# A change to a kernel

A Trainium2 kernel in raw Bass. Each change is traced through the code before it is run; then its result is given, and at the end why.

## The inputs

From the reference program:

~~~python
D_MODEL = 1024
BATCH = 1
SEQ = 512
DEPTH = 1
NSA_HEADS = 8
NSA_KV_GROUPS = 2
NSA_HEAD_DIM = 64
CMP_BLOCK = 32
CMP_STRIDE = 16
CMP_HIDDEN = 128
SEL_BLOCK = 64
SEL_TOPK = 8
WINDOW = 512
Q_BLOCK = 128
GLA_HEADS = 4
GLA_DK = 64
GLA_DV = 128
GLA_CHUNK = 64
GLA_LOWRANK = 16
GLA_TAU = 16.0
D_FF = 2816
EPS = 1e-6
NEG_INF = -1e30
FORCE = 1e9
NSA_Q_W = NSA_HEADS * NSA_HEAD_DIM
NSA_KV_W = NSA_KV_GROUPS * NSA_HEAD_DIM
GLA_K_W = GLA_HEADS * GLA_DK
GLA_V_W = GLA_HEADS * GLA_DV
D_MIX = NSA_Q_W + GLA_V_W
IN_SPLITS = (NSA_Q_W, NSA_KV_W, NSA_KV_W, NSA_KV_W, NSA_KV_W, NSA_KV_W, NSA_KV_W, NSA_HEADS * 3, GLA_K_W, GLA_K_W, GLA_V_W, GLA_V_W, GLA_LOWRANK)
D_IN_PROJ = sum(IN_SPLITS)
D_POOL = D_MODEL
POOL_GROUPS = 4
POOL_GROUP_DIM = D_POOL // POOL_GROUPS
POOL_WINDOWS = (2, 4, 8, 16)
D_MLSTM = D_MODEL
MLSTM_HEADS = 4
HEAD_DIM = D_MLSTM // MLSTM_HEADS
N_DIRS = 2
CONV_WIDTH = 5
CHUNK = 128
N_BRANCHES = 2
NEG_INIT = -1e30
_drawn_inputs = setup_inputs
def setup_inputs(seed=0):
    out = dict(first_inputs(seed))
    for name, value in second_inputs(seed + 1).items():
        if name != "x":
            out[name + "_2"] = value
    return out
def setup_inputs(seed=0):
    import zlib
    import numpy as np
    out = dict(_drawn_inputs(seed))
    spreads = {}
    factors = {'ffn1_norm': 3.915,
     'nsa_pe_k': 64.0,
     'nsa_pe_v': 32.961,
     'gla_norm': 21.793,
     'ffn2_norm': 5.996,
     'conv_qk_b_2': 8.0,
     'b_igate_2': 51.494,
     'nsa_w1_k': 5.354,
     'nsa_w2_k': 5.082}
    for name, (base, spread) in spreads.items():
        noise = np.random.default_rng([zlib.crc32(name.encode()), seed]).standard_normal(out[name].shape)
        drawn = base * np.exp(spread * noise) if base else spread * noise
        out[name] = __import__('jax').numpy.asarray(drawn.astype(out[name].dtype))
    for name, factor in factors.items():
        out[name] = (out[name] * factor).astype(out[name].dtype)
    return out
~~~

## The kernel

This version passes the check below. Parts that the changes do not touch are left out, as marked.

~~~python
from contextlib import ExitStack
import concourse.bass as bass
import numpy as np
from concourse import mybir
F32 = mybir.dt.float32
F32R = mybir.dt.float32r
I32 = mybir.dt.int32
ALU = mybir.AluOpType
ACT = mybir.ActivationFunctionType
AX = mybir.AxisListType
P = 128
T = 512
D = 1024
DC = D // P
TT = T // P
# ... lines 16 to 19 left out
NH, NG, DH = 8, 2, 64
HPG = NH // NG
CMP_BLOCK, CMP_STRIDE, CMP_HID = 32, 16, 128
NCMP = (T - CMP_BLOCK) // CMP_STRIDE + 1
NC32 = NCMP + 1
GH, GDK, GDV, GC = 4, 64, 128, 64
# ... lines 26 to 28 left out
VW = MD + 1
# ... lines 30 to 32 left out
MT_KC, MT_VC, MT_GATE, MT_GK, MT_GQ, MT_Q, MT_VS, MT_VW, MT_KS, MT_KW, MT_GR, MT_GV = (
    0, 1, 2, 3, 5, 7, 11, 12, 13, 14, 15, 19)
MTILES = 23
def kept(t):
    return t if t < MT_Q else t - HPG
RING = 3
POOL_ADDS = 4
PV_BANK = 4
# ... lines 41 to 47 stand in the diff
U_PROJ = U_FFN1 + FFN_UNITS
U_MIXOUT = U_PROJ + MTILES
U_FFN2 = U_MIXOUT + DC
V_UNITS = DC // 2
# ... lines 52 to 82 left out
        self.engine, self.sem, self.n, self.offset = engine, sem, 0, 0
# ... lines 84 to 88 left out
        self.offset, self.per, self.first = i * per, per, self.n
# ... lines 90 to 92 left out
def build(nc, dram, out):
    with ExitStack() as ctx:
        def sb(name, shape, dt=F32, scope=ctx):
            return scope.enter_context(nc.sbuf_tensor(name, shape, dt))
        def sem(name):
            return ctx.enter_context(nc.semaphore(name))
        ps = ctx.enter_context(nc.psum_tensor("ps", [P, 8, T], F32))
# ... lines 100 to 121 left out
        ident, ones = c_("ident"), c_("ones")
# ... lines 123 to 131 left out
        mixer = ExitStack()
        own = ExitStack()
        queries = sb("queries", [P, HPG, T], F32, own)
        own.close()
        o_hi = sb("o_hi", [P, HPG, T], F32R, mixer)
        own = ExitStack()
        cbias = sb("cbias", [P, TT * NH * NC32], F32, own)
        own.close()
        o_lo = sb("o_lo", [P, HPG, T], F32R, mixer)
        own = ExitStack()
        w1 = sb("w1", [P, 2, CMP_BLOCK // 2, CMP_HID], F32, own)
        own.close()
        pc_t = sb("pc_t", [P, NH, T], F32, mixer)
        third_t = pc_t[:, 4:4 + NG, :]
        gel_four, pc_t = pc_t[:, NG, 0:NG * HPG * NC32].rearrange("p (g n) -> p g n", g=NG), pc_t[:, 0:NG, :]
        own = ExitStack()
        gtmp = sb("gtmp", [P, 8, T], F32, own)
        own.close()
# ... lines 150 to 155 stand in the diff
        gel = sb("gel", [P, 2, NG * NC32], F32, mixer)
        kc_t = sb("kc_t", [P, NC32], F32, mixer)
# ... lines 158 to 165 stand in the diff
        state = sb("state", [P, 2, 2, GDV], F32, mixer)
        mixer.close()
        second = ExitStack()
        n_hi = sb("n_hi", [P, DC, T], F32R, second)
# ... lines 170 to 206 left out
        prob = scr[:, 0:2 * RING, :]
        def turned(m, g):
            return third_t[:, g, :] if m % 3 == 2 else prob_t[:, 2 * (m % 3) + g, :]
        def tile_(t):
            return proj[:, kept(t), :]
# ... lines 212 to 236 left out
        score_ready, neg_done, exp_done = sem("score_ready"), sem("neg_done"), sem("exp_done")
        prob_done, turn_ready, prob_t_done = sem("prob_done"), sem("turn_ready"), sem("prob_t_done")
        pv_done, oc_done = sem("pv_done"), sem("oc_done")
        o_hi_done, o_lo_done = sem("o_hi_done"), sem("o_lo_done")
# ... lines 241 to 243 left out
        kst_copied, gv_copied = sem("kst_copied"), sem("gv_copied")
        a_ready, a_done, a_used, i_used = sem("a_ready"), sem("a_done"), sem("a_used"), sem("i_used")
        add_ready, state_done = sem("add_ready"), sem("state_done")
        gsq_done, grms_done = sem("gsq_done"), sem("grms_done")
        grstd_done, o_copied, go_scaled = sem("grstd_done"), sem("o_copied"), sem("go_scaled")
        rl_done = sem("rl_done")
# ... lines 250 to 268 left out
        down_done = sem("down_done")
        silu_done = sem("silu_done")
        hid_done, hid_hi_done, hid_lo_done = sem("hid_done"), sem("hid_hi_done"), sem("hid_lo_done")
        x_done = sem("x_done")
# ... lines 273 to 281 stand in the diff
        row_args, row_exp = sem("row_args"), sem("row_exp")
        edge_done, edge_exp = sem("edge_done"), sem("edge_exp")
        tokrow_ready, tokrow_done = sem("tokrow_ready"), sem("tokrow_done")
        ev_done = sem("ev_done")
# ... lines 286 to 366 left out
        def _(pool):
# ... lines 368 to 382 left out
            for tt in range(TT):
                own = o_tok[:, tt, :].rearrange("p (h d) -> p h d", h=GH)
                pool.wait_ge(o_copied, tt + 1)
# ... lines 386 to 392 left out
            for n in range(POOL_ADDS):
                pool.wait_ge(sum_done, n + 1)
                nc.gpsimd.tensor_tensor(sum_piece(n), sum_piece(n), x_piece(n), ALU.add).then_inc(x_out_pool, 1)
        @block.tensor
        def _(pe):
# ... lines 398 to 448 left out
            def spread_columns(bank, columns):
                for q in range(TT):
                    mm = nc.tensor.matmul(ps[:, bank, q * P:(q + 1) * P], columns[:, q:q + 1].to_broadcast([P, P]),
                                          ident, start=True, stop=True)
# ... lines 453 to 575 left out
            def compressed_heads():
                pe.wait_ge(gate_done, 1)
                pe.wait_ge(gel_done, 2 + NG)
# ... lines 579 to 592 left out
            def compressed_scores():
                pe.wait_ge(proj_done, 2 + MT_Q + HPG)
# ... lines 595 to 604 left out
            def turn_values():
                for b, t in enumerate((MT_VS, MT_VW)):
                    pe.wait_ge(proj_done, 2 + t + 1)
                    for tt in range(TT):
                        at = slice(tt * P, (tt + 1) * P)
                        mm = nc.tensor.transpose(ps[:, 4 + b, at], tile_(t)[:, at], ident)
                    mm.then_inc(tok_ready, 1)
            def turn_compressed():
                pe.wait_ge(cprob_done, 1)
                pe.wait_ge(tok_done, 2)
                for g in range(NG):
                    for qt in range(TT):
                        four = c_score[:, qt, g * HPG:(g + 1) * HPG, :].rearrange("p h n -> p (h n)")
                        mm = nc.tensor.transpose(ps[:, 4 + g, qt * P:(qt + 1) * P], four, ident)
                    mm.then_inc(cmp_pe, 1)
            def turn_linear_values(h):
                pe.wait_ge(proj_done, 2 + MT_GV + h + 1)
                for tt in range(TT):
# ... lines 623 to 662 stand in the diff
                                                  pc_t[r, g, :], start=False, stop=True, skip_group_check=True)
# ... lines 664 to 679 stand in the diff
                        at = n % 2 * 2 * GDV + m * GDV
                        mm = nc.tensor.matmul(ps[r, ADD_BANK, at:at + GDV],
                                              kst_tok[ck, tt, m * P + half * GDK:m * P + (half + 1) * GDK],
                                              gv_tok[ck, tt, h * GDV:(h + 1) * GDV], start=True, stop=True,
                                              skip_group_check=True)
# ... lines 685 to 690 stand in the diff
                                              gv_tok[:, tt, h * GDV:(h + 1) * GDV], start=(m == 0), stop=False, skip_group_check=True)
                    mm.then_inc(i_used, 1)
                def linear_inter(n):
                    if n:
                        pe.wait_ge(state_done, n)
                        for h, m, half in HEADS_OF:
                            r = slice(half * GDK, (half + 1) * GDK)
                            ck, at = slice(n % 2 * GC, (n % 2 + 1) * GC), O_AT + m * P
                            mm = nc.tensor.matmul(ps[ck, HALF_BANK + half, at:at + P], q_in[r, m, n * GC:(n + 1) * GC],
                                                  state[r, m, n % 2, :], start=False, stop=False,
                                                  skip_group_check=True)
                        mm.then_inc(a_used, 1)
                def linear_turn(tt):
                    pe.wait_ge(go_scaled, tt + 1)
                    if tt == TT - 1:
                        pe.wait_ge(go_done, 1)
                    for h, m, half in HEADS_OF:
# ... lines 708 to 749 stand in the diff
                def __getitem__(self, at):
                    return (self.first if at[1] < HPG else self.second)[at]
            def to_stream(u0, n, hi, lo, ready):
                def two(i, chunks=None):
                    for j in range(2):
                        pe.wait_ge(x_done, DC * n + 2 * i + j - 1)
                        tile_unit(unit(u0 + j, 2, i), 2 + j, hi, lo, chunks if j == 0 else None, first=HPG)
# ... lines 757 to 798 left out
            def mlstm(h, units=True, core=True):
# ... lines 800 to 834 left out
                def step(n):
# ... lines 836 to 967 left out
        def _(act):
            def head(un):
                u, turn, slot = un
                act.wait_ge(raw_full[slot], 16 * (turn + 1))
                act.wait_ge(unit_done, u - 1)
                nc.scalar.activation(w_hi[:, slot, :], w_raw[:, slot, :], ACT.Copy).then_inc(w_hi_done, 1)
# ... lines 974 to 984 left out
            def raw_head(n, c, gain):
# ... lines 986 to 989 left out
                nc.scalar.activation(h_hi[:, c, :], x[:, c, :], ACT.Copy, scale=weight(gain, c)).then_inc(raw_hi_done, 1)
            def root(n):
                act.wait_ge(ssq_done, n + 1)
                nc.scalar.activation(r_col[:, :], ps[:, 0, 0:TT], ACT.Sqrt, scale=1.0 / D, bias=c_("eps")).then_inc(rms_done, 1)
            def root_row(n):
                act.wait_ge(spread_done, n + 1)
                nc.scalar.activation(r_row[:, :], ps[:, 6 if n == 3 else 1, :], ACT.Copy).then_inc(r_row_done, 1)
            def root_of_both():
                act.wait_ge(ssq_done, 4)
                nc.scalar.activation(x_col[:, :], ps[:, 5, 0:TT], ACT.Sqrt, scale=1.0 / D, bias=c_("eps")).then_inc(rms_done, 1)
                act.wait_ge(mean_done, 1)
                nc.scalar.activation(r_col[:, :], g_col[:, 0:TT], ACT.Sqrt, scale=1.0 / D, bias=c_("eps")).then_inc(rms_done, 1)
            def stream_head(c):
                act.wait_ge(hn_done, c + 1)
                nc.scalar.activation(n_hi[:, c, :], ps[:, STREAM_BANKS[c % 2], :], ACT.Copy).then_inc(hn_hi_done, 1)
            def ffn(u0, n, norm_of, gain):
                def pair(i, first=False):
                    for f in range(2):
# ... lines 1008 to 1019 left out
                        nc.scalar.activation(hid_hi[:, bass.ds(2 * i + f, 1), :].rearrange("p a t -> p (a t)"),
                                             hid[:, f, :], ACT.Copy).then_inc(hid_hi_done, 1)
# ... lines 1022 to 1044 left out
            def project():
# ... lines 1046 to 1056 left out
                def linear_gate(u):
                    act.wait_ge(proj_done, 2 + u + 1)
                    nc.scalar.activation(tile_(u), tile_(u), ACT.Silu).then_inc(gr_done, 1)
                for u in range(MTILES):
# ... lines 1061 to 1073 left out
                    elif u == 9:
# ... lines 1075 to 1079 left out
                        for g in range(NG):
                            own = gel[:, 1, g * NCMP:g * NCMP + NC32].unsqueeze(1).to_broadcast([P, HPG, NC32])
                            nc.scalar.activation(gel_four[:, g, :].rearrange("p (j n) -> p j n", j=HPG), own, ACT.Copy
                                                 ).then_inc(gel_done, 1)
                    elif u == 14:
                        act.wait_ge(cexp_ready, 1)
                        flat = c_score.rearrange("p q h n -> p (q h n)")
                        nc.scalar.activation(flat, flat, ACT.Exp).then_inc(cexp_done, 1)
                    elif u == 18:
                        act.wait_ge(cmp_pe, 6)
                        nc.scalar.activation(pc_t[:, 1, :], ps[:, 5, :], ACT.Copy).then_inc(pct_done[1], 1)
# ... lines 1091 to 1097 left out
            def linear_values(h):
                act.wait_ge(gv_turned, h + 1)
                nc.scalar.activation(gv_tok[:, :, h * GDV:(h + 1) * GDV],
                                     ps[:, GV_BANKS[h], :].rearrange("p (q d) -> p q d", q=TT), ACT.Copy
                                     ).then_inc(gv_copied, 1)
            def duplicate():
                act.wait_ge(proj_done, 2 + 2)
                for s in range(2):
                    for g in range(NG):
                        for half in range(2):
                            act.dma_start(dup[half * DH:(half + 1) * DH, 2 * s + g, :],
                                          tile_(MT_KC + s)[g * DH:(g + 1) * DH]).then_inc(dup_in, 16)
            def decay_arguments():
                for m in range(2):
                    act.wait_ge(z_ready, m + 1)
                    nc.scalar.activation(gtmp[:, 4 * m, :], ps[:, 6 + m, :], ACT.Identity, bias=p_("b_a", m, m + 1))
                    link(nc.scalar.activation(gtmp[:, 4 * m + 1, :], ps[:, 6 + m, :], ACT.Abs, bias=p_("b_a", m, m + 1)))
            def logarithms():
                for m in range(2):
                    link(nc.scalar.activation(gtmp[:, 4 * m + 2, :], gtmp[:, 4 * m + 1, :], ACT.Exp, scale=-1.0))
                for m in range(2):
                    nc.scalar.activation(gtmp[:, 4 * m + 1, :], gtmp[:, 4 * m + 2, :], ACT.Ln, bias=c_("one")
                                         ).then_inc(gln_done, 1)
            def decays(m):
                b = gtmp[:, 4 * m + 3, :]
                act.wait_ge(b_done, m + 1)
                nc.scalar.activation(decay[:, m, :], b, ACT.Exp, scale=1.0 / 16).then_inc(eb_done, 1)
                nc.scalar.activation(gtmp[:, 4 * m + 1, :], b, ACT.Exp, scale=-1.0 / 16).then_inc(eb_done, 1)
# ... lines 1126 to 1147 stand in the diff
                def linear_squares(tt):
                    act.wait_ge(a_used, 2 * tt + 1)
                    for h, m, half in HEADS_OF:
                        k, at = 2 * half + m, O_AT + m * P
                        nc.scalar.activation(square_junk[:, k * P:(k + 1) * P], ps[:, HALF_BANK + half, at:at + P], ACT.Square,
                                             accum_out=g_col[:, tt * GH + k:tt * GH + k + 1]).then_inc(gsq_done, 1)
                def linear_root():
                    act.wait_ge(gsq_done, GH * TT)
                    nc.scalar.activation(g_col[:, :], g_col[:, :], ACT.Sqrt, scale=1.0 / GDV, bias=c_("eps")
                                         ).then_inc(grms_done, 1)
# ... lines 1158 to 1178 stand in the diff
                head_of(HPG - 1)
            def to_stream(u0, n, gain):
                for c in range(DC - 1):
                    head(unit(u0 + c + 2))
                    if c < HPG:
# ... lines 1184 to 1186 left out
                for c in range(HPG, DC):
# ... lines 1188 to 1190 left out
            def take_values(half):
                act.wait_ge(unit_done, U_VALUES[half] + V_UNITS)
                for tt in range(TT):
                    nc.scalar.activation(values_out_of(tt, half), ps[:, tt, :].rearrange("p (h d) -> p h d", h=2), ACT.Copy,
                                         scale=r_col[:, tt:tt + 1]).then_inc(values_out, 1)
# ... lines 1196 to 1218 left out
            def scale_x(c):
                nc.scalar.activation(x[:, c, :], x[:, c, :], ACT.Copy, scale=p_("g_final", c, c + 1)).then_inc(xg_done, 1)
            def gate_logarithms():
# ... lines 1222 to 1226 left out
                nc.scalar.activation(rows_of[1], rows_of[2], ACT.Ln, bias=c_("one")).then_inc(row_l, 1)
            def row_exponentials():
                act.wait_ge(edge_done, 1)
                nc.scalar.activation(edge[:, 4, :], edge[:, 4, :], ACT.Exp).then_inc(edge_exp, 1)
# ... lines 1231 to 1235 left out
                nc.scalar.activation(row_i[0:64, :], raw_i, ACT.Copy).then_inc(row_exp, 1)
            def mlstm(h, units=True, core=True):
# ... lines 1238 to 1251 left out
                def centre(j):
# ... lines 1253 to 1256 left out
                    nc.scalar.activation(scr[:, 2 + j % 2, :], ps[:, head_bank(j, core), :], ACT.Copy,
                                         scale=p_("conv_w")[:, bass.ds(at, 1)])
# ... lines 1259 to 1271 left out
                def decays(d):
                    act.wait_ge(dlog_done, 2 * p + d + 1)
                    nc.scalar.activation(d_mat[:, d, :], d_mat[:, d, :], ACT.Exp).then_inc(dexp_done, 1)
# ... lines 1275 to 1284 left out
                def y_head():
                    for e in range(2):
                        act.wait_ge(y_done, Y_FREE + 2 * p + e + 1)
                        nc.scalar.activation(y_hi[:, bass.ds(2 * p + e, 1), :].rearrange("p a t -> p (a t)"),
                                             yb[:, e, :], ACT.Copy).then_inc(y_hi_done, 1)
                before = {1: [lambda: decays(0), lambda: decays(1)], 6: [squared, root], HEAD_UNITS: [y_head]}
                for j in range(HEAD_UNITS + 1):
# ... lines 1292 to 1300 left out
                    for i in () if units else GATE_B_AT_ACT[j]:
# ... lines 1302 to 1305 left out
                        nc.scalar.activation(merged[:, i, :], ps[:, i % 2, :], ACT.Sigmoid,
                                             bias=p_("b_merge", DC + i, DC + i + 1)).then_inc(ev_done, 1)
# ... lines 1308 to 1311 left out
            def merge_a():
                with act.Fori(0, DC // 2) as i:
                    for j in range(2):
# ... lines 1315 to 1317 left out
                        nc.scalar.activation(gate[:, j, :], ps[:, 4 + 2 * j, :], ACT.Sigmoid,
                                             bias=p_("b_merge")[:, bass.ds(2 * i + j, 1)]).then_inc(mg_sig, 1)
# ... lines 1320 to 1322 left out
                        nc.scalar.activation(m_hi[:, at, :], merged[:, at, :], ACT.Copy).then_inc(m_hi_done, 1)
            def pooled():
                act.wait_ge(mg_done, DC + 2)
                act.dma_start(inv_count[:, :, :].rearrange("p w t -> p (w t)"), dram["inv_count"]).then_inc(inv_in, 16)
                def pool_head(c):
                    act.wait_ge(pool_done, c + 1)
                    nc.scalar.activation(y_hi[:, c, :], scr[:, c, :], ACT.Copy).then_inc(y_hi_done, 1)
                for j in range(DC):
# ... lines 1331 to 1336 left out
                    nc.scalar.activation(u_pad[:, j % 2, 8:8 + T], ps[:, 2 + j % 2, :], ACT.Copy).then_inc(ev_done, 1)
# ... lines 1338 to 1351 left out
                for n in range(2):
                    head(unit(U_MIX2 + n + 2))
                    for c in range(4 * n, 4 * n + 4):
                        act.wait_ge(y_done, Y_FREE + 2 * MH + c + 1)
                        nc.scalar.activation(y_hi[:, c, :], scr[:, c, :], ACT.Copy).then_inc(y_hi_done, 1)
            def output():
# ... lines 1358 to 1360 left out
                for tt in range(TT - 1):
                    act.wait_ge(out_done, tt + 1)
                    nc.scalar.activation(merged[:, 2 * (tt % 2):2 * (tt % 2) + 2, :], ps[:, 2 * tt:2 * tt + 2, :], ACT.Square,
                                         accum_out=g_col[:, tt:tt + 1]).then_inc(osq_done, 1)
# ... lines 1365 to 1367 left out
                for half in range(2):
                    act.wait_ge(out_done, TT + half)
                    nc.scalar.activation(merged[:, 2 + half, :], ps[:, 2 * TT - 2 + half, :], ACT.Square,
                                         accum_out=g_col[:, TT - 1 + half:TT + half]).then_inc(osq_done, 1)
                    act.wait_ge(osq_done, TT + half)
                    if half == 0:
                        nc.scalar.activation(g_col[:, TT - 1:TT], g_col[:, TT - 1:TT], ACT.Identity, scale=1.0 / D,
                                             bias=c_("eps")).then_inc(half_done, 1)
# ... lines 1376 to 1383 left out
            def first_head(u):
                act.wait_ge(raw_full[u], 16)
                nc.scalar.activation(w_hi[:, u, :], w_raw[:, u, :], ACT.Copy).then_inc(w_hi_done, 1)
# ... lines 1387 to 1413 left out
        def _(dve):
# ... lines 1415 to 1431 left out
            def inverse(n):
                dve.wait_ge(rms_done, n + 1)
                nc.vector.reciprocal(r_col[:, :], r_col[:, :]).then_inc(rstd_done, 1)
# ... lines 1435 to 1443 left out
            def ffn(u0, n, norm_of, gain):
# ... lines 1445 to 1464 left out
                for half in range(2):
                    for d in range(4 * half, 4 * half + 4):
# ... lines 1467 to 1470 left out
                        nc.vector.scalar_tensor_tensor(x[:, d, :], ps[:, d, :], 0.5, x[:, d, :],
                                                       ALU.mult, ALU.add).then_inc(x_done, 1)
# ... lines 1473 to 1488 left out
            def beside_projections():
# ... lines 1490 to 1508 left out
                for m in range(2):
# ... lines 1510 to 1512 left out
                    nc.vector.tensor_tensor_scan(s[3], c_("keep"), s[2], 0.0, ALU.mult, ALU.add).then_inc(b_done, 1)
# ... lines 1514 to 1563 left out
                chain.link(nc.vector.reciprocal(c_max[:, :], c_sum[:, :]))
                g0 = gate_tok[:, :, :].rearrange("p q (h b) -> p (q h) b", b=3)[:, :, 0]
# ... lines 1566 to 1571 left out
                nc.vector.tensor_copy(pc_t[:, 0, :], ps[:, 4, :]).then_inc(pct_done[0], 1)
                take(19, 21)
                biases(0)
                negative(0)
# ... lines 1576 to 1610 stand in the diff
                                            ALU.subtract).then_inc(o_lo_done, 1)
                def linear_mask(tt):
                    dve.wait_ge(a_ready, tt + 1)
                    if tt:
                        dve.wait_ge(i_used, tt)
                    nc.vector.copy_predicated(intra[:, :, :, :],
                                              c_("gmask").bitcast(I32).unsqueeze(1).unsqueeze(1).to_broadcast([P, 2, 2, P]),
                                              ps[:, HALF_BANK:HALF_BANK + 2, 0:O_AT].rearrange("p e (m t) -> p e m t", m=2)).then_inc(a_done, 1)
                def linear_state(n):
                    dve.wait_ge(add_ready, n + 1)
                    if n >= 1:
                        dve.wait_ge(state_done, n)
                    if n >= 2:
                        dve.wait_ge(a_used, n - 1)
                    for m in range(2):
                        at = n % 2 * 2 * GDV + m * GDV
                        new, add = state[:, m, (n + 1) % 2, :], ps[:, ADD_BANK, at:at + GDV]
                        if n == 0:
                            ins = nc.vector.tensor_copy(new, add)
                        else:
                            end = n * GC + GC - 1
                            ins = nc.vector.scalar_tensor_tensor(new, state[:, m, n % 2, :], decay[:, m, end:end + 1], add,
                                                                 ALU.mult, ALU.add)
                    ins.then_inc(state_done, 1)
                def linear_copy(tt):
                    dve.wait_ge(gsq_done, GH * (tt + 1))
                    nc.vector.tensor_copy(o_tok[:, tt, :].rearrange("p (e d) -> p e d", e=2),
                                          ps[:, HALF_BANK:HALF_BANK + 2, O_AT:T]).then_inc(o_copied, 1)
                def linear_out(tt):
                    dve.wait_ge(go_turned, tt + 1)
                    dve.wait_ge(gr_done, GH)
# ... lines 1642 to 1677 stand in the diff
                    dve.wait_ge(unit_done, u0 + c + 1)
                    nc.vector.tensor_tensor(x[:, c, :], ps[:, 2 + c % 2, :], x[:, c, :], ALU.add).then_inc(x_done, 1)
                    if c < HPG:
                        raw_tail(n, c, gain)
                    if 1 <= c < DC - 1:
                        add_square(n, c)
                for c in range(HPG, DC):
# ... lines 1685 to 1762 left out
            def mlstm(h, units=True, core=True):
# ... lines 1764 to 1815 left out
                def step(n):
                    s, d = STEPS[n]
                    c = chunk_of(s, d)
                    if s < NCH - 1:
# ... lines 1820 to 1823 left out
                        for e in range(2):
                            new, add = c_state[:, d, e, :], ps[:, add_bank(n) + e, 0:VW]
# ... lines 1826 to 1842 left out
                def roots():
                    dve.wait_ge(hrms_done, p + 1)
                    nc.vector.reciprocal(r_col[:, :], r_col[:, :]).then_inc(hrstd_done, 1)
# ... lines 1846 to 1893 left out
            def merge_a():
                with dve.Fori(0, DC // 2) as i:
                    chain.enter(i, 2)
                    for j in range(2):
# ... lines 1898 to 1902 left out
                        nc.vector.tensor_tensor(m, m, gate[:, j, :], ALU.add).then_inc(mg_done, 1)
# ... lines 1904 to 1907 left out
            def pooled():
# ... lines 1909 to 1911 left out
                def tail(c, first):
                    dve.wait_ge(y_hi_done, first + c + 1)
                    nc.vector.tensor_tensor(y_lo[:, c, :], scr[:, c, :], y_hi[:, c, :].bitcast(F32), ALU.subtract
                                            ).then_inc(y_lo_done, 1)
                for c in range(DC):
# ... lines 1917 to 1920 left out
                    src, span, turn = u, 1, 0
                    while span < w:
# ... lines 1923 to 1925 left out
                        src, span, turn = dst, 2 * span, 1 - turn
# ... lines 1927 to 1959 left out
            dve.sem_inc(o_lo_done, 1)
# ... lines 1961 to 1991 left out
        at, width = CONSTS[name]
# ... lines 1993 to 2066 left out
        at, width = PARAMS[name]
# ... lines 2068 to 2105 left out
~~~

## The check

Each version is built for the chip and then run in the instruction-level simulator with its race detector on. The run must end, and the outputs must be finite and agree with the reference within bounds. A version can fail by a data race, a semaphore race, a deadlock, NaN or inf, wrong values, a read of memory that it has not written, or a refusal by the build. The simulator fills memory that was never written with NaN and refuses most reads of bytes that still belong to an earlier tile.

## Change 1, to the kernel above

~~~diff
--- before.py
+++ after.py
@@ -41,7 +41,8 @@
 HALF_BANK, ADD_BANK = 5, 7
 O_AT = 2 * P
 GO_BANKS = (6, 7, 5, 6)
-LIN_SLOTS = 6
+LIN_SLOTS = 3
+GO_SLOT = 15
 GV_BANKS = (5, 7, 6, 4)
 FFN_UNITS = 2 * FT + FT
 U_FFN1 = 0
@@ -150,6 +151,7 @@
         prob_t = sb("prob_t", [P, 4, T], F32, mixer)
         bias = sb("bias", [P, NG, T], F32, mixer)
         beyond = sb("beyond", [P, 2, T], F32, mixer)
+        nmax, psum_l = beyond[:, 0, 0:4 * RING], beyond[:, 1, 0:4 * RING]
         proj = sb("proj", [P, MTILES - HPG, T], F32, mixer)
         v_tok = sb("v_tok", [P, TT, 2, NG * DH], F32, mixer)
         gate_tok = sb("gate_tok", [P, TT, 3 * NH], F32, mixer)
@@ -158,8 +160,6 @@
         vc_tok = sb("vc_tok", [P, NG, DH], F32, mixer)
         c_max = sb("c_max", [P, TT * NH], F32, mixer)
         c_sum = sb("c_sum", [P, TT * NH], F32, mixer)
-        nmax = sb("nmax", [P, 2 * RING], F32, mixer)
-        psum_l = sb("psum_l", [P, 2 * RING], F32, mixer)
         decay = sb("decay", [P, 2, T], F32, mixer)
         gv_tok = sb("gv_tok", [P, TT, GH * GDV], F32, mixer)
         intra = sb("intra", [P, 2, 2, P], F32, mixer)
@@ -273,9 +273,21 @@
         dve_chain = sem("dve_chain")
         act_chain = sem("act_chain")
         out_sem = sem("out_sem")
-        PAIRS = [(j, b, qt) for j in range(HPG) for b in range(2) for qt in range(TT)]
-        NPAIR = len(PAIRS)
-        PER_J = NPAIR // HPG
+        BATCH_PARTS = [((0, 3),), ((0, 0), (0, 2)), ((0, 1), (1, 1)), ((1, 0), (1, 2)), ((1, 3),)]
+        PER_J = len(BATCH_PARTS)
+        NBATCH = HPG * PER_J
+        def parts_of(n):
+            at, found = 0, []
+            for i, (b, qt) in enumerate(BATCH_PARTS[n % PER_J]):
+                w = (qt + 1) * P
+                found.append((i, b, qt, at, w))
+                at += w
+            assert at == T
+            return n // PER_J, found
+        def parts_before(n):
+            return sum(len(BATCH_PARTS[k % PER_J]) for k in range(n))
+        def column(n, i, g):
+            return 4 * (n % RING) + 2 * i + g
         HEADS_OF = [(h, h // 2, h % 2) for h in range(GH)]
         x_out, x_out_pool = sem("x_out"), sem("x_out_pool")
         rows_in, row_l = sem("rows_in"), sem("row_l")
@@ -623,40 +635,41 @@
                     at = slice(tt * P, (tt + 1) * P)
                     mm = nc.tensor.transpose(ps[:, GV_BANKS[h], at], tile_(MT_GV + h)[:, at], ident)
                 mm.then_inc(gv_turned, 1)
-            def scores(m):
-                j, b, qt = PAIRS[m]
-                w = (qt + 1) * P
-                for g in range(NG):
-                    r = slice(g * DH, (g + 1) * DH)
-                    if m >= 1:
-                        pe.wait_ge(neg_done, 2 * m - 1 + g)
-                    nc.tensor.matmul(ps[:, g, 0:w], queries[r, j, qt * P:(qt + 1) * P],
-                                     tile_((MT_KS, MT_KW)[b])[r, 0:w], start=True, stop=True
-                                     ).then_inc(score_ready, 1)
+            def scores(n):
+                j, parts = parts_of(n)
+                for i, b, qt, at, w in parts:
+                    for g in range(NG):
+                        r = slice(g * DH, (g + 1) * DH)
+                        if n >= 1 and i == 0:
+                            pe.wait_ge(neg_done, 2 * parts_before(n) - 1 + g)
+                        nc.tensor.matmul(ps[:, g, at:at + w], queries[r, j, qt * P:(qt + 1) * P],
+                                         tile_((MT_KS, MT_KW)[b])[r, 0:w], start=True, stop=True
+                                         ).then_inc(score_ready, 1)
             def attention():
-                def turn(m):
-                    j, b, qt = PAIRS[m]
+                def turn(n):
                     for g in range(NG):
-                        pe.wait_ge(prob_done, 2 * m + g + 1)
-                        if m >= 1:
-                            pe.wait_ge(prob_t_done, 2 * m - 1 + g)
+                        pe.wait_ge(prob_done, 2 * parts_before(n + 1) - 1 + g)
+                        if n >= 1:
+                            pe.wait_ge(prob_t_done, 2 * n - 1 + g)
+                        for kt in range(TT):
+                            at = slice(kt * P, (kt + 1) * P)
+                            mm = nc.tensor.transpose(ps[:, 2 + g, at], prob[:, 2 * (n % RING) + g, at], ident)
+                        mm.then_inc(turn_ready, 1)
+                def values(n):
+                    j, parts = parts_of(n)
+                    if n % PER_J == 0:
+                        pe.wait_ge(o_lo_done, j + 1)
+                    pe.wait_ge(prob_t_done, 2 * n + 2)
+                    for i, b, qt, first, w in parts:
                         for kt in range(qt + 1):
-                            at = slice(kt * P, (kt + 1) * P)
-                            mm = nc.tensor.transpose(ps[:, 2 + g, at], prob[:, 2 * (m % RING) + g, at], ident)
-                        mm.then_inc(turn_ready, 1)
-                def values(m):
-                    j, b, qt = PAIRS[m]
-                    if m % PER_J == 0:
-                        pe.wait_ge(o_lo_done, j + 1)
-                    pe.wait_ge(prob_t_done, 2 * m + 2)
-                    for kt in range(qt + 1):
-                        for g in range(NG):
-                            mm = nc.tensor.matmul(ps[g * DH:(g + 1) * DH, PV_BANK, qt * P:(qt + 1) * P],
-                                                  v_tok[:, kt, b, g * DH:(g + 1) * DH],
-                                                  turned(m, g)[:, kt * P:(kt + 1) * P],
-                                                  start=(m % PER_J == 0), stop=False, skip_group_check=True)
+                            at = slice(first + kt * P, first + (kt + 1) * P)
+                            for g in range(NG):
+                                mm = nc.tensor.matmul(ps[g * DH:(g + 1) * DH, PV_BANK, qt * P:(qt + 1) * P],
+                                                      v_tok[:, kt, b, g * DH:(g + 1) * DH], turned(n, g)[:, at],
+                                                      start=(n % PER_J == 0 and kt == 0), stop=False,
+                                                      skip_group_check=True)
                     mm.then_inc(pv_done, 1)
-                    if m % PER_J == PER_J - 1:
+                    if n % PER_J == PER_J - 1:
                         r = slice(j * NC32, (j + 1) * NC32)
                         for g in range(NG):
                             mm = nc.tensor.matmul(ps[g * DH:(g + 1) * DH, PV_BANK, :], vc_tok[r, g, :],
@@ -664,16 +677,18 @@
                         mm.then_inc(oc_done, 1)
                 def linear_scores(tt):
                     tok = slice(tt * P, (tt + 1) * P)
-                    if tt:
-                        pe.wait_ge(o_copied, tt)
+                    if tt == 0:
+                        pe.wait_ge(gv_copied, GH)
+                    else:
+                        pe.wait_ge(a_done, tt)
                     for h, m, half in HEADS_OF:
                         r = slice(half * GDK, (half + 1) * GDK)
                         mm = nc.tensor.matmul(ps[:, HALF_BANK + half, m * P:(m + 1) * P], k_in[r, m, tok], q_in[r, m, tok],
                                               start=True, stop=True)
                     mm.then_inc(a_ready, 1)
                 def state_addition(n):
-                    if n:
-                        pe.wait_ge(state_done, n)
+                    if n >= 2:
+                        pe.wait_ge(state_done, n - 1)
                     tt, ck = n // 2, slice(n % 2 * GC, (n % 2 + 1) * GC)
                     for h, m, half in HEADS_OF:
                         r = slice(half * GDK, (half + 1) * GDK)
@@ -685,6 +700,8 @@
                     mm.then_inc(add_ready, 1)
                 def linear_intra(tt):
                     pe.wait_ge(a_done, tt + 1)
+                    if tt:
+                        pe.wait_ge(o_copied, tt)
                     for h, m, half in HEADS_OF:
                         at = O_AT + m * P
                         mm = nc.tensor.matmul(ps[:, HALF_BANK + half, at:at + P], intra[:, half, m, :],
@@ -708,42 +725,39 @@
                         at = (2 * half + m) * GDV
                         mm = nc.tensor.transpose(ps[:, GO_BANKS[tt], h * P:(h + 1) * P], o_tok[:, tt, at:at + GDV], ident)
                     mm.then_inc(go_turned, 1)
-                def linear(m):
-                    tt, step = m // LIN_SLOTS, m % LIN_SLOTS
-                    if tt < TT:
-                        if step == 0 and tt:
-                            state_addition(2 * tt)
-                        elif step == 1:
-                            if tt == 0:
-                                pe.wait_ge(gv_copied, GH)
-                                state_addition(0)
-                            linear_scores(tt)
-                        elif step == 2:
-                            linear_intra(tt)
-                            linear_inter(2 * tt)
-                        elif step == 3:
-                            linear_inter(2 * tt + 1)
-                            if tt < TT - 1:
-                                state_addition(2 * tt + 1)
-                    elif 26 <= m < 26 + TT:
-                        linear_turn(m - 26)
-                for m in range(NPAIR):
-                    if m + 2 < NPAIR:
-                        scores(m + 2)
-                    if m == 0:
+                def linear_states(tt):
+                    linear_inter(2 * tt)
+                    linear_inter(2 * tt + 1)
+                    for n in (2 * tt + 1, 2 * tt + 2):
+                        if n < T // GC - 1:
+                            state_addition(n)
+                for n in range(NBATCH):
+                    tt, step = (n - 1) // LIN_SLOTS, (n - 1) % LIN_SLOTS
+                    beside = 1 <= n and tt < TT
+                    late = n % PER_J == 2 and n > 2
+                    if n + 2 < NBATCH:
+                        scores(n + 2)
+                    if n == 0:
                         pe.wait_ge(pct_done[0], 1)
                         turn_linear_values(2)
                         turn_linear_values(3)
-                    linear(m)
-                    late = m % PER_J == 2 and m > 2
+                    if beside and step == 0:
+                        linear_scores(tt)
+                    if n >= 2 and not late:
+                        values(n - 2)
+                    if n == 1:
+                        state_addition(0)
+                    elif beside and step == 2:
+                        linear_states(tt)
+                    if beside and step == 1:
+                        linear_intra(tt)
+                    if GO_SLOT <= n < GO_SLOT + TT:
+                        linear_turn(n - GO_SLOT)
+                    turn(n)
                     if late:
-                        turn(m)
-                    if m >= 2:
-                        values(m - 2)
-                    if not late:
-                        turn(m)
-                values(NPAIR - 2)
-                values(NPAIR - 1)
+                        values(n - 2)
+                values(NBATCH - 2)
+                values(NBATCH - 1)
             class Joined:
                 def __init__(self, first, second):
                     self.first, self.second = first, second
@@ -1126,22 +1140,20 @@
                 act.wait_ge(kst_diff, m + 1)
                 nc.scalar.activation(gtmp[:, 4 * m + 2, :], gtmp[:, 4 * m + 2, :], ACT.Exp,
                                      scale=1.0 / 16).then_inc(kst_exp, 1)
-            def exponent(m):
-                w = (PAIRS[m][2] + 1) * P
-                for g in range(NG):
-                    r = 2 * (m % RING) + g
-                    act.wait_ge(neg_done, 2 * m + g + 1)
-                    nc.scalar.activation(prob[:, r, 0:w], prob[:, r, 0:w], ACT.Exp, scale=-1.0,
-                                         bias=nmax[:, r:r + 1], accum_out=psum_l[:, r:r + 1]).then_inc(exp_done, 1)
+            def exponent(n):
+                for i, b, qt, at, w in parts_of(n)[1]:
+                    for g in range(NG):
+                        own, col = prob[:, 2 * (n % RING) + g, at:at + w], column(n, i, g)
+                        act.wait_ge(neg_done, 2 * (parts_before(n) + i) + g + 1)
+                        nc.scalar.activation(own, own, ACT.Exp, scale=-1.0, bias=nmax[:, col:col + 1],
+                                             accum_out=psum_l[:, col:col + 1]).then_inc(exp_done, 1)
             def attention():
-                def copy(m):
-                    w = (PAIRS[m][2] + 1) * P
-                    if m >= 3:
-                        act.wait_ge(pv_done, m - 2)
+                def copy(n):
+                    if n >= 3:
+                        act.wait_ge(pv_done, n - 2)
                     for g in range(NG):
-                        act.wait_ge(turn_ready, 2 * m + g + 1)
-                        nc.scalar.activation(turned(m, g)[:, 0:w], ps[:, 2 + g, 0:w], ACT.Copy
-                                             ).then_inc(prob_t_done, 1)
+                        act.wait_ge(turn_ready, 2 * n + g + 1)
+                        nc.scalar.activation(turned(n, g), ps[:, 2 + g, :], ACT.Copy).then_inc(prob_t_done, 1)
                 def head_of(j):
                     act.wait_ge(oc_done, j + 1)
                     nc.scalar.activation(o_hi[:, j, :], ps[:, PV_BANK, :], ACT.Copy).then_inc(o_hi_done, 1)
@@ -1158,21 +1170,22 @@
                 def linear_head(h):
                     act.wait_ge(go_done, TT)
                     nc.scalar.activation(h_hi[:, 4 + h, :], gated_v[:, h, :], ACT.Copy).then_inc(go_hi, 1)
-                for m in range(NPAIR):
-                    if m == 0:
+                for n in range(NBATCH):
+                    if n == 0:
                         linear_values(2)
                         linear_values(3)
-                    if m + 2 < NPAIR:
-                        exponent(m + 2)
-                    copy(m)
-                    if m % PER_J == 1 and m > 1:
-                        head_of(m // PER_J - 1)
-                    if m % LIN_SLOTS == 4 and m < TT * LIN_SLOTS:
-                        linear_squares(m // LIN_SLOTS)
-                    if m == 23:
+                    if n + 2 < NBATCH:
+                        exponent(n + 2)
+                    copy(n)
+                    if n % PER_J == 1 and n > 1:
+                        head_of(n // PER_J - 1)
+                    if n and n % LIN_SLOTS == 0 and n <= TT * LIN_SLOTS:
+                        linear_squares(n // LIN_SLOTS - 1)
+                    if n == TT * LIN_SLOTS + 1:
                         linear_root()
-                    if m >= 30:
-                        linear_head(m - 30)
+                    if n == NBATCH - 1:
+                        linear_head(0)
+                        linear_head(1)
                 load_root()
                 for h in range(2, GH):
                     linear_head(h)
@@ -1576,35 +1589,36 @@
                 take(21, 22)
             def biases(j):
                 if j:
-                    dve.wait_ge(neg_done, 2 * PER_J * j)
+                    dve.wait_ge(neg_done, 2 * parts_before(PER_J * j))
                 for g in range(NG):
                     h = j + HPG * g
                     ins = nc.vector.tensor_scalar(bias[:, g, :], c_("dist"), c_("slope")[:, h:h + 1], None, ALU.mult)
                 ins.then_inc(bias_done, 1)
                 dve.wait_ge(bias_done, j + 1)
-            def negative(m):
-                j, b, qt = PAIRS[m]
-                w = (qt + 1) * P
-                for g in range(NG):
-                    r = 2 * (m % RING) + g
-                    dve.wait_ge(score_ready, 2 * m + g + 1)
-                    if m >= RING:
-                        dve.wait_ge(turn_ready, 2 * (m - RING) + g + 1)
-                    nc.vector.tensor_tensor_reduce(prob[:, r, 0:w], ps[:, g, 0:w], bias[:, g, T - w:T],
-                                                   -1.0, 3.0e38, ALU.add, ALU.min, nmax[:, r:r + 1]
-                                                   ).then_inc(neg_done, 1)
+            def negative(n):
+                for i, b, qt, at, w in parts_of(n)[1]:
+                    for g in range(NG):
+                        col = column(n, i, g)
+                        dve.wait_ge(score_ready, 2 * (parts_before(n) + i) + g + 1)
+                        if n >= RING and i == 0:
+                            dve.wait_ge(turn_ready, 2 * (n - RING) + g + 1)
+                        nc.vector.tensor_tensor_reduce(prob[:, 2 * (n % RING) + g, at:at + w], ps[:, g, at:at + w],
+                                                       bias[:, g, T - w:T], -1.0, 3.0e38, ALU.add, ALU.min,
+                                                       nmax[:, col:col + 1]).then_inc(neg_done, 1)
             def attention():
-                def finish(m):
-                    j, b, qt = PAIRS[m]
-                    w, r = (qt + 1) * P, 2 * (m % RING)
-                    dve.wait_ge(exp_done, 2 * m + 2)
-                    nc.vector.reciprocal(psum_l[:, r:r + 2], psum_l[:, r:r + 2]).then_inc(rl_done, 1)
-                    dve.wait_ge(rl_done, m + 1)
-                    for g in range(NG):
-                        h = j + HPG * g
-                        nc.vector.tensor_scalar(prob[:, r + g, 0:w], prob[:, r + g, 0:w], psum_l[:, r + g:r + g + 1],
-                                                gate_tok[:, qt, 3 * h + b + 1:3 * h + b + 2], ALU.mult, ALU.mult
-                                                ).then_inc(prob_done, 1)
+                def finish(n):
+                    j, parts = parts_of(n)
+                    sums = psum_l[:, column(n, 0, 0):column(n, 0, 0) + 2 * len(parts)]
+                    dve.wait_ge(exp_done, 2 * parts_before(n + 1))
+                    nc.vector.reciprocal(sums, sums).then_inc(rl_done, 1)
+                    dve.wait_ge(rl_done, n + 1)
+                    for i, b, qt, at, w in parts:
+                        for g in range(NG):
+                            h, col = j + HPG * g, column(n, i, g)
+                            own = prob[:, 2 * (n % RING) + g, at:at + w]
+                            nc.vector.tensor_scalar(own, own, psum_l[:, col:col + 1],
+                                                    gate_tok[:, qt, 3 * h + b + 1:3 * h + b + 2], ALU.mult, ALU.mult
+                                                    ).then_inc(prob_done, 1)
                 def tail_of(j):
                     dve.wait_ge(o_hi_done, j + 1)
                     nc.vector.tensor_tensor(o_lo[:, j, :], ps[:, PV_BANK, :], o_hi[:, j, :].bitcast(F32),
@@ -1642,36 +1656,34 @@
                     own = gated_v[:, :, tt * P:(tt + 1) * P]
                     nc.vector.scalar_tensor_tensor(own, ps[:, GO_BANKS[tt], :].rearrange("p (h t) -> p h t", h=GH), p_("g_gla"), own,
                                                    ALU.mult, ALU.mult).then_inc(go_done, 1)
-                def linear(m):
-                    tt, step = m // LIN_SLOTS, m % LIN_SLOTS
-                    if tt < TT:
-                        if step == 0 and tt:
-                            linear_state(2 * tt)
-                        elif step == 1:
-                            if tt == 0:
-                                linear_state(0)
+                def linear(n):
+                    tt, step = (n - 1) // LIN_SLOTS, (n - 1) % LIN_SLOTS
+                    if 1 <= n <= TT * LIN_SLOTS + 1 and step == 0:
+                        if tt < TT:
                             linear_mask(tt)
-                        elif step == 3 and tt < TT - 1:
-                            linear_state(2 * tt + 1)
-                        elif step == 5:
-                            linear_copy(tt)
-                    elif m == 24:
+                        if tt:
+                            linear_copy(tt - 1)
+                    elif 1 <= n <= TT * LIN_SLOTS and step == 1:
+                        if tt:
+                            linear_state(2 * tt - 1)
+                        linear_state(2 * tt)
+                    elif n == TT * LIN_SLOTS + 2:
                         dve.wait_ge(grms_done, 1)
                         nc.vector.reciprocal(g_col[:, :], g_col[:, :]).then_inc(grstd_done, 1)
-                    elif 26 <= m < 26 + TT:
-                        linear_out(m - 26)
+                    elif GO_SLOT <= n < GO_SLOT + TT:
+                        linear_out(n - GO_SLOT)
                 negative(1)
-                for m in range(NPAIR):
-                    finish(m)
-                    if m == 0:
+                for n in range(NBATCH):
+                    finish(n)
+                    if n == 0:
                         take(22, 23)
-                    if m % PER_J == 2 and m > 2:
-                        tail_of(m // PER_J - 1)
-                    if m + 2 < NPAIR:
-                        if (m + 2) % PER_J == 0:
-                            biases((m + 2) // PER_J)
-                        negative(m + 2)
-                    linear(m)
+                    if n % PER_J == 2 and n > 2:
+                        tail_of(n // PER_J - 1)
+                    if n + 2 < NBATCH:
+                        if (n + 2) % PER_J == 0:
+                            biases((n + 2) // PER_J)
+                        negative(n + 2)
+                    linear(n)
                 tail_of(HPG - 1)
             def to_stream(u0, n, gain):
                 for c in range(DC):
~~~

### Trace

1. The diff, hunk by hunk.
 - Constants: `LIN_SLOTS` becomes 3, `GO_SLOT = 15` is new.
 - SBUF: `nmax` and `psum_l` become views of `beyond` (12 columns each); their own tensors go.
 - `BATCH_PARTS`, `parts_of`, `parts_before`, `column` replace `PAIRS`.
 - PE: `scores`, `turn`, `values` go by batch (banks 0/1, 2/3, 4).
 - PE: `linear_scores` waits `a_done` instead of `o_copied`; `state_addition` waits one step less; `linear_intra` gains `o_copied`; the loop is rescheduled.
 - ACT: `exponent`, `copy` and loop. DVE: `biases`, `negative`, `finish`, `linear` and loop.

2. Batch arithmetic. Widths are 512; 128+384; 256+256; 128+384; 512, so the assert holds. `PER_J` = 5, `NBATCH` = 20, 8 parts per j. `column` reaches 4·2+2+1 = 11, inside 12. `finish` takes `2 * len(parts)` contiguous columns from `column(n,0,0)`, which are exactly those written.

3. Do `nmax`/`psum_l` land on live bytes? `gtmp` is [P,8,T], closed before `prob_t` (4), `bias` (2), `beyond` (2), so the views lie on `gtmp[:,6]` and `gtmp[:,7]`, the m=1 decay scratch. `kst_exp` writes `gtmp[:,6]`; its consumers are in left-out lines. `biases(0)` already overwrites `gtmp[:,4:6]` before `negative(0)`. Not decidable from print; no fault is claimed.

4. Accumulation in bank 4. Batch 0 is (0,3): `start=(n % PER_J == 0 and kt == 0)` holds once for each g. The Trainium skill's PSUM page says such a start clears the bits of the whole bank on the written quadrants. Then kt 1..3 add; batch 1 overwrites qt 0 and 2; batch 2's (0,1) overwrites and (1,1) adds; batches 3 and 4 add. The sums are right. Batch 5 waits `o_lo_done` 2, and with the left-out initial `sem_inc(o_lo_done, 1)` that is `tail_of(0)`.

5. Semaphore counts for softmax. Scores(1) waits `neg_done` 1+g: batch 0 gives two. Scores(2) waits 5+g: batch 1 gives 3,4 (i=0) and 5,6 (i=1), so bank 0 is free at 5. `turn(1)` waits `prob_done` 5+g, the last part's g. `negative(3)` waits `turn_ready` g+1, `copy(3)` waits `pv_done` 1. Last batch 19: `parts_before(20)` = 32, wait 64 on `exp_done`, which matches. No count is off.

6. Within one two-part batch, who holds bank g? PE order for batch 1: i0g0 writes bank 0 columns 0:128 (`score_ready` 3), i0g1 bank 1 (4), i1g0 bank 0 columns 128:512 (5), i1g1 bank 1 (6). Only `if n >= 1 and i == 0` waits, so i=1 has no wait. DVE's `negative(1)` for i0g0 waits `2 * (1 + 0) + 0 + 1` = 3 and reads `ps[:, 0, 0:128]`. Question: does anything hold i1g0 until that read is over, or hold the read until i1g0 is done? The read needs only 3; the matmul needs nothing from DVE after `neg_done` 1 and 2. Nothing orders them. All 128 partitions are involved on both sides, so TensorE writes bank 0 while VectorE may read bank 0 in the same quadrants. The columns differ, but the PSUM page says an access to another address in the same bank and quadrant still collides. The same holds for bank 1, and for all three two-part batches of every j: twelve batches. Before the change each `scores(m)` wrote a bank once and waited for its read.

7. `state_addition`: does the looser wait expose bank 7 likewise? At batch 3 PE issues additions 1 and 2 after `linear_inter(1)` waited `state_done` 1, so `linear_state(0)` is over. `linear_state(1)` stands at DVE batch 5; before it, at batch 4, `negative(6)` waits `turn_ready` 7 and 8, from `turn(3)`, which follows `linear_states(0)` on PE. Matmuls complete in order on that queue, so addition 2 is over. This one closes.

8. `linear_scores(1)` at PE batch 4 writes banks 5 and 6, columns 0:256, after `a_done` 1. ACT runs `linear_squares(0)` at batch 3, after `copy(3)`, reading columns 256:512 of the same banks. PE between: `turn(3)`, `scores(6)` (waits `neg_done` of batch 5), then the write. No wait covers `gsq_done`; formerly `o_copied` did, since `linear_copy` waits `gsq_done`. A second unordered same-bank pair, PE write against ACT read. `linear_mask(1)` (DVE read) may meet the same squares. `linear_copy(0)` itself follows `linear_mask(1)`, which waits `a_ready` 2, so it is ordered after the write; `linear_intra(1)` waits `o_copied` 1.

9. Deadlock. PE batch 2 `linear_intra(0)` waits `a_done` 1 from DVE batch 1, which needs `negative(3)`, thus scores(3), issued at PE batch 1, and `turn(0)`: both earlier. PE batch 3 `linear_inter(1)` waits `state_done` 1 from DVE batch 2, needing scores(4), issued at PE batch 2, and `turn(1)`. `linear_turn(0)` at 15 needs `grstd_done` at DVE 14, `grms_done` at ACT 13, and squares at ACT 12. `linear_out(3)` at DVE 18 precedes `linear_head` at ACT 19. No cycle.

10. Weighing. Values, counts and waits between engines come out consistent, and the space shrinks. What stands is a PSUM bank shared by two engines with no order: bank 0/1 between `scores` part 1 and `negative` part 0, from batch 1 on, met first; then banks 5/6 between `linear_scores` and `linear_squares`. The columns are disjoint, so a check by bytes alone would let both through; by bank, as the Trainium skill describes the memory, both conflict. The aliasing in step 3 is a lesser unknown. The forecast is a bank conflict reported as a data race.

Verdict before the run: it fails with a data race (chance of passing: 32 in 100).

### Result

The version failed with a data race.

~~~text
PsumBankConflict: PSUM bank conflict (core 0): DVE READ(ps) and the earlier PE WRITE(ps) both use PSUM bank 0, partitions 0-31, and nothing orders them: the earlier instruction is PE instruction #2235 and engine DVE is only synchronized with PE instructions through #2233.
Prior Instruction I-1497 :  PE Matmult out=[dt.float32@ps_set+128:[[4096, 128], [1, 384]]] in=[dt.float32@proj_set+4608:[[9728, 64], [1, 384]], dt.float32@queries_set+256:[[2048, 64], [1, 128]]] start_tensor_calc=True stop_tensor_calc=True tile_size=(64, 128) tile_position=(0, 0)  update:S[score_ready]++1
Current Instruction I-6974 : DVE TENSOR_TENSOR_REDUCE_ADD_MIN wait:S[score_ready]>=3 out=[dt.float32@scr_set+1024:[[4096, 128], [1, 128]], dt.float32@beyond_set+4:[[1024, 128], [1, 1]]] in=[dt.float32@ps_set:[[4096, 128], [1, 128]], dt.float32@bias_set+384:[[1024, 128], [1, 128]], 300000000000000000000000000000000000000, -1] isa_opcode=174 verify=True op_name=TENSOR_TENSOR_REDUCE_ADD_MIN rd1_en=True subdim=0 shape=CustomDveShape.TTSS imm2=0.0 row=1 perf_max=0 stateful=False 
~~~

## Trying a fix

Step 6 found it: PE #2235 is batch 1's second bank 0 score matmul, `score_ready` 5, while DVE waits only for 3, PE #2233. The read must wait for the batch's last write to its bank. Step 8's banks 5/6 pair needs `gsq_done` before `linear_scores`.

~~~diff
--- before.py
+++ after.py
@@ -682,4 +682,5 @@
                     else:
                         pe.wait_ge(a_done, tt)
+                        pe.wait_ge(gsq_done, GH * tt)
                     for h, m, half in HEADS_OF:
                         r = slice(half * GDK, (half + 1) * GDK)
@@ -1600,5 +1601,5 @@
                     for g in range(NG):
                         col = column(n, i, g)
-                        dve.wait_ge(score_ready, 2 * (parts_before(n) + i) + g + 1)
+                        dve.wait_ge(score_ready, 2 * parts_before(n + 1) - 1 + g)
                         if n >= RING and i == 0:
                             dve.wait_ge(turn_ready, 2 * (n - RING) + g + 1)
~~~

Batch 1 now waits for 5 and 6, the last writes to banks 0 and 1; one-part batches keep their counts. `linear_scores(1)` waits for 4 squares, issued at ACT batch 3, whose needs PE meets by `turn(3)`, so no cycle appears. Bank 7 stays ordered through `turn`. Unprinted uses of `beyond` and of `square_junk` under the new schedule are the remaining risk, though a pass is the likelier outcome. Chance of passing: 83 in 100.

The patched version failed with a data race.

~~~text
PsumBankConflict: PSUM bank conflict (core 0): PE WRITE(ps) and the earlier PE WRITE(ps) both use PSUM bank 7, partitions 0-31, and nothing orders them: the earlier instruction is PE instruction #2343 and engine PE is only synchronized with PE instructions through #2306. PSUM collision: two Tensor Engine matmuls from different row tiles (stationary operands at SBUF partitions 64 and 0, tiling mode 64x64) write the same PSUM bank quadrant (partitions 0-63 and 0-63) without ordering. The PE array runs different row tiles of one tiling mode concurrently; on trn2 this is NRT error 1004 (PSUM_COLLISION) at 4 or more fp32 columns per matmul and silently wrong sums at 1-2 columns. Order the two with a semaphore wait, or put them on different banks. (neuron-cc's scheduler fences such pairs, in a pass concourse does not run; Tile serializes the accesses to each PSUM bank.)
[cut]
~~~

### A second try, on top of the first

The first faults no longer show; the run stops at one they hid. By count, earlier PE #2343 is the third matmul of `state_addition(1)`, and #2306 the last of `scores(4)`, which DVE read before `state_done` 1. `ck` gives additions 1 and 2 stationary rows 64 and 0, both writing bank 7 on partitions 0-63. Change 1 issues them back to back in `linear_states`, and its looser wait, `pe.wait_ge(state_done, n - 1)`, asks only `state_done` 1 of addition 2. The old wait also covered the previous addition. Step 7 missed this pair of writes; additions 3/4 and 5/6 repeat it. Addition n needs `add_ready` n, raised by the last matmul of addition n - 1. Restoring `state_done` n would deadlock: `linear_state(1)` follows a wait on `turn(3)`. The message is cut after its advice.

~~~diff
--- before.py
+++ after.py
@@ -691,4 +691,5 @@
                     if n >= 2:
                         pe.wait_ge(state_done, n - 1)
+                        pe.wait_ge(add_ready, n)
                     tt, ck = n // 2, slice(n % 2 * GC, (n % 2 + 1) * GC)
                     for h, m, half in HEADS_OF:
~~~

Before addition n exactly n additions have raised `add_ready`, so the count is met by PE's own earlier work and no cycle can form. It orders both row tiles in bank 7 for 2, 4 and 6; the odd ones already follow `linear_inter`. `scores` and `linear_inter` keep one row half per bank, so neither repeats the slip. Left over are unprinted scratch uses and later stages not yet reached, which hold the estimate below certainty. Chance of passing: 84 in 100.

The patched version passed the check.

The `add_ready` line is all that differs between the failing run and this one, so the run bears it out; the two lines of the first try were only run together, and the patched version was not run on a chip. It cures the conflicts by real waits. Given up are the overlap of `linear_scores` with the squares, an early read of part 0 and any overlap of additions 2, 4 and 6 with the ones before them. "Bank 7 stays ordered through `turn`", in the first forecast, holds for DVE's reads only, not between additions. No other printed place needs mending.

## Why change 1 failed

For the first fault the PSUM page of the Trainium skill decides: a TensorE write and a VectorE read in one bank and quadrant conflict even at disjoint columns. The earlier kernel wrote each bank once per `scores(m)`, so waiting for that matmul sufficed. On a chip an overlap gives `PSUM_COLLISION`, status 1004, and wrong read data.

The second fault has its own rule, on the same page and in the second message: matmuls from different row tiles of one tiling mode must not write one bank and quadrant at once, and queue order alone does not prevent it. Before the change each `state_addition(n)` waited for `state_done` n, which stood behind the previous addition through `add_ready`.

The trace in hindsight. The forecast was right. Step 6 decided it, with the message's pair and count. Step 5's "No count is off" is false: `negative(1)` needs a higher `score_ready`, as step 6 shows. Step 10 repeats the slip in "Values, counts and waits between engines come out consistent", and its list of what stands lacks a fault. Step 7 rightly orders DVE's read of bank 7 after addition 2, but asks nothing about additions 1 and 2, two row tiles in that bank; the second run showed them. Step 4 is false in "left-out initial `sem_inc(o_lo_done, 1)`": `dve.sem_inc(o_lo_done, 1)` is printed. Step 8's fault holds on paper: no run reported it, and the patched version waits for `gsq_done`. Step 9's link from `grstd_done` to `linear_turn` rests on left-out Pool lines. Step 3's doubt rested on left-out lines too; the patched version keeps those views and passed, so the check finds no fault in them.

To carry over. When a change packs several matmuls into one PSUM bank before a reader on another engine, check that every one of those writes in the reader's quadrants is ordered with the read, whatever the columns: either the reader waits for the write, or the write waits for the read. When it loosens a wait between matmuls, check also that those from different row tiles of one tiling mode stay ordered where they write the same bank and quadrant.
